# A change to a kernel

A Trainium2 kernel in Tile. Each change is traced through the code before it is run; then its result is given, and at the end why.

## The inputs

From the reference program:

~~~python
D_MODEL = 2048
BATCH = 1
SEQ = 512
DEPTH = 1
DEC_BATCH = 8
DEC_SEQ = 8
PAST_LEN = 4096
PAGE_SIZE = 128
LRU_WIDTH = D_MODEL // 2
SC_WIDTH = D_MODEL - LRU_WIDTH
LRU_HEADS = 16
LRU_HEAD_DIM = LRU_WIDTH // LRU_HEADS
LRU_CONV = 4
LRU_C = 8.0
SC_GROUPS = 16
SC_CONV = 3
IN_COLS = 2 * LRU_WIDTH + 3 * SC_WIDTH
PEER_HEADS = 8
N_KEYS = 128
N_EXPERTS = N_KEYS * N_KEYS
PEER_TOPK = 16
QUERY_DIM = 256
HALF_DIM = QUERY_DIM // 2
PEER_BLOCK = 128
EPS = 1e-6
kernel_name = "hymba_rglru_shortconv_peer_adaln_step"
_drawn_inputs = setup_inputs
def setup_inputs(seed: int = 0) -> dict:
    key = jax.random.key(seed)
    ks = jax.random.split(key, 32)
    f32 = jnp.float32
    nrm = lambda k, shape, s: jax.random.normal(k, shape, f32) * s
    d = D_MODEL
    a0 = jax.random.uniform(ks[20], (DEPTH, LRU_WIDTH), f32, 0.9, 0.999)
    sig = a0 ** (1.0 / LRU_C)
    return {
        "x_prompt": nrm(ks[0], (BATCH, SEQ, d), 1.0),
        "x_sample": nrm(ks[1], (DEC_BATCH, DEC_SEQ, d), 1.0),
        "c_prompt": nrm(ks[2], (BATCH, d), 1.0),
        "c_sample": nrm(ks[3], (DEC_BATCH, d), 1.0),
        "state_lru_h": nrm(ks[4], (DEPTH, DEC_BATCH, LRU_WIDTH), 0.5),
        "state_lru_conv": nrm(ks[5], (DEPTH, DEC_BATCH, LRU_CONV - 1, LRU_WIDTH), 1.0),
        "state_sconv": nrm(ks[6], (DEPTH, DEC_BATCH, SC_CONV - 1, SC_WIDTH), 1.0),
        "w_ada": nrm(ks[7], (DEPTH, d, 6 * d), 0.3 * d ** -0.5),
        "b_ada": nrm(ks[8], (DEPTH, 6 * d), 0.01),
        "norm1_g": 1.0 + nrm(ks[9], (DEPTH, d), 0.02),
        "norm2_g": 1.0 + nrm(ks[10], (DEPTH, d), 0.02),
        "w_in": nrm(ks[11], (DEPTH, d, IN_COLS), d ** -0.5),
        "lru_conv_w": nrm(ks[12], (DEPTH, LRU_CONV, LRU_WIDTH), LRU_CONV ** -0.5),
        "lru_conv_b": nrm(ks[13], (DEPTH, LRU_WIDTH), 0.01),
        "lru_wa": nrm(ks[14], (DEPTH, LRU_HEADS, LRU_HEAD_DIM, LRU_HEAD_DIM), LRU_HEAD_DIM ** -0.5),
        "lru_ba": nrm(ks[15], (DEPTH, LRU_WIDTH), 0.01),
        "lru_wx": nrm(ks[16], (DEPTH, LRU_HEADS, LRU_HEAD_DIM, LRU_HEAD_DIM), LRU_HEAD_DIM ** -0.5),
        "lru_bx": nrm(ks[17], (DEPTH, LRU_WIDTH), 0.01),
        "lru_lambda": jnp.log(sig / (1.0 - sig)),
        "sconv_w": nrm(ks[18], (DEPTH, SC_CONV, SC_WIDTH), SC_CONV ** -0.5),
        "gnorm_lru_g": 1.0 + nrm(ks[19], (DEPTH, LRU_WIDTH), 0.02),
        "gnorm_sc_g": 1.0 + nrm(ks[21], (DEPTH, SC_WIDTH), 0.02),
        "w_out": nrm(ks[22], (DEPTH, d, d), d ** -0.5),
        "peer_wq": nrm(ks[23], (DEPTH, d, PEER_HEADS * QUERY_DIM), d ** -0.5),
        "peer_sub_keys": nrm(ks[24], (DEPTH, 2, N_KEYS, HALF_DIM), HALF_DIM ** -0.5),
        "peer_u": nrm(ks[25], (DEPTH, N_EXPERTS, d), d ** -0.5),
        "peer_v": nrm(ks[26], (DEPTH, N_EXPERTS, d), 0.3),
        "final_g": 1.0 + nrm(ks[27], (d,), 0.02),
    }
def setup_inputs(seed=0):
    import zlib
    import numpy as np
    out = dict(_drawn_inputs(seed))
    spreads = {}
    factors = {'norm2_g': 42.897,
     'lru_ba': 30.896,
     'lru_bx': 8.0,
     'gnorm_lru_g': 92.943,
     'gnorm_sc_g': 87.816,
     'final_g': 22.396}
    for name, (base, spread) in spreads.items():
        noise = np.random.default_rng([zlib.crc32(name.encode()), seed]).standard_normal(out[name].shape)
        drawn = base * np.exp(spread * noise) if base else spread * noise
        out[name] = __import__('jax').numpy.asarray(drawn.astype(out[name].dtype))
    for name, factor in factors.items():
        out[name] = (out[name] * factor).astype(out[name].dtype)
    return out
~~~

## The kernel

This version passes the check below. Parts that the changes do not touch are left out, as marked.

~~~python
from contextlib import ExitStack
import concourse.bass as bass
from concourse import mybir
F32 = mybir.dt.float32
F32R = mybir.dt.float32r
I32 = mybir.dt.int32
U32 = mybir.dt.uint32
AF = mybir.ActivationFunctionType
ALU = mybir.AluOpType
AX = mybir.AxisListType
PSUM = bass.MemoryType.PSUM
DRAM = bass.MemoryType.DRAM
D = 2048
KD = 16
NP = 512
NB = 8
NS = 8
T = NP + NB * NS
# ... lines 19 to 21 left out
NCTX = 1 + NB
W = 1024
KW = 8
EPS = 1e-6
NEG = -3.0e38
NA = NP
# ... lines 28 to 31 left out
GROUPS = (8,) * 9 + (4,)
VQ = 4
VC = D // VQ
TC = 32
# ... lines 36 to 38 left out
RB = 5
RV = 7
ENDS = 1
LATE_K = 8
LATE = 1
PIECE = 5.5
BEHIND = 6.0
RATE = (1.0, 1.7)
PIECE_G = 6.3
HEADS_COUNTED = 4
# ... lines 49 to 55 stand in the diff
TK = 16
HD = 8
NPK = HD * TK
KM = 8
C_BADA = 0
C_N1 = 96
C_N2 = 112
C_CW = 128
C_CB = 160
C_BA = 168
# ... lines 66 to 73 left out
def build(ctx, tc, A, O, dbg=None):
    nc = tc.nc
    V, S, PE, G = nc.vector, nc.scalar, nc.tensor, nc.gpsimd
    const = ctx.enter_context(tc.tile_pool(name="const", bufs=1))
# ... lines 78 to 80 left out
    dr = ctx.enter_context(tc.tile_pool(name="dr", bufs=1, space=DRAM))
    def dump(name, ap):
        if dbg is not None and name in dbg:
            nc.sync.dma_start(dbg[name], ap)
    cols = const.tile([128, C_ALL], F32, name="cols")
    nc.sync.dma_start(cols, A["cols"])
# ... lines 87 to 94 left out
    ident = const.tile([128, 128], F32, name="ident")
    V.tensor_scalar(ident, iota, rowi, None, op0=ALU.is_equal)
    def top16_step(i, vals, idx, src):
        a = slice(0, 8) if i < 3 else slice(8, 16)
        if i in (0, 3):
            V.max(vals[:, a], src)
        elif i == 2:
            V.match_replace(src, vals[:, a], src, NEG)
        else:
            V.max_index(idx[:, a], vals[:, a], src)
# ... lines 105 to 116 left out
    def stream_w(src, nm, share=8):
        his, los = zip(*[half_w(src, nm, hf, share) for hf in range(2)])
        return his, los
# ... lines 120 to 122 left out
    def half_w(src, nm, hf, share=8):
        raw = ws.tile([128, 8, 128], F32, name=f"raw_{nm}_{hf}", tag="wraw", bufs=2)
        nc.sync.dma_start(raw, src[hf])
        return split_w(raw, nm, hf, share)
    def split_w(raw, nm, hf, share=8):
# ... lines 128 to 132 left out
    def mm3(outs, his, los, movs, ks=range(KD)):
# ... lines 134 to 150 left out
    x1d = dr.tile([128, KD, T], F32, name="x1d")
    h2d = dr.tile([NA, D], F32, name="h2d")
    mods = {}
    p1 = ExitStack()
    c1 = p1.enter_context(tc.tile_pool(name="c1", bufs=1))
    adap = p1.enter_context(tc.tile_pool(name="adap", bufs=1))
    big = p1.enter_context(tc.tile_pool(name="big", bufs=1))
    wk = p1.enter_context(tc.tile_pool(name="wk", bufs=1))
    p1p = ExitStack()
    pp = p1p.enter_context(tc.tile_pool(name="pp", bufs=2, space=PSUM))
    pst = p1p.enter_context(tc.tile_pool(name="pst", bufs=2, space=PSUM))
    pax = ExitStack()
    pa = pax.enter_context(tc.tile_pool(name="pa", bufs=1, space=PSUM))
    ct = c1.tile([128, KD, NCTX], F32, name="ct")
    nc.sync.dma_start(ct, A["ct"])
    cpad = c1.tile([128, KD, 32], F32, name="cpad")
    V.memset(cpad, 0.0)
    th = cpad[:, :, 0:NCTX]
    S.activation(th, ct, AF.Tanh, scale=0.5)
    V.tensor_scalar(th, th, 0.5, 0.5, op0=ALU.mult, op1=ALU.add)
    V.tensor_mul(th, th, ct)
    pms = {}
    wa_turn, wa_n = [0], [4]
    def wa_tile(shape, nm):
        wa_turn[0] += 1
        return adap.tile(shape, F32, name=nm, tag=f"wa{wa_turn[0] % wa_n[0]}")
    def ada_mm(j, hc, kq, stat=None):
        if kq == 0:
            pms[j, hc] = pa.tile([128, 512], F32, name=f"ada{j}_{hc}", tag="ada")
        acc = pms[j, hc]
        w = wa_tile([128, 4, 512], f"wa{j}_{hc}_{kq}")
        nc.sync.dma_start(w, A["w_ada"][kq * 512:(kq + 1) * 512, j * D + hc * 512:j * D + (hc + 1) * 512].rearrange(
            "(g p) c -> p g c", p=128) if stat is None else A[j][hc, kq])
        n = 32 if stat is None else NG
        for g in range(4):
            o = n * g % 128
            PE.matmul(acc[o:o + n, :], (cpad if stat is None else stat)[:, 4 * kq + g, :], w[:, g, :],
                      start=kq == 0 and n * g < 128, stop=kq == 3 and n * (3 - g) < 128)
        if kq == 3:
            pms[j, hc] = wk.tile([128, 512], F32, name=f"part{j}_{hc}", tag="part", bufs=1)
            with tc.high_priority():
                S.activation(pms[j, hc], acc, AF.Copy)
    def ada_out(j, hc):
        part = pms.pop((j, hc))
# ... lines 195 to 201 stand in the diff
        m = mods[j][:, 4 * hc:4 * hc + 4, :]
        def b(c):
            return col(c + 4 * hc, 4)[:, :, None].to_broadcast([128, 4, NCTX])
        V.tensor_tensor(m, pm, b(C_BADA + j * KD), op=ALU.add)
        if j in (1, 4):
            V.scalar_tensor_tensor(m, m, 1.0, b(C_N1 if j == 1 else C_N2), op0=ALU.add, op1=ALU.mult)
    def square_sum(src, k, st, nm):
        if k == 0:
            st.append(wk.tile([128, T], F32, name=f"sqa_{nm}", tag="R", bufs=1)[:, :NP])
            S.activation(st[0], src, AF.Square)
        else:
            sq = wk.tile([128, T], F32, name=f"sq_{nm}_{k}", tag="sq", bufs=2)[:, :NP]
            S.activation(sq, src, AF.Square)
            (G if k % 2 and k < 7 else V).tensor_add(st[0], st[0], sq)
    TB = [0, 128, 256, 384, T - 128]
    def norm_stats(st, n, nm, nb=QT):
        pc = (pst.tile([128, 512], F32, name=f"pc_{nm}", tag="st") if nb == QT else
              pa.tile([128, len(TB)], F32, name=f"pc_{nm}", tag="pm"))[:, :nb]
        for i, a in enumerate(TB[:nb]):
            PE.matmul(pc[:, i:i + 1], st[0][:, a:a + 128], ones[:, 0:1], start=True, stop=True)
        c = wk.tile([128, 3, len(TB)], F32, name=f"rc_{nm}", tag="rc", bufs=1)
        rstd(c[:, 0, :nb], pc, n, c[:, 1, :nb], c[:, 2, :nb])
        def spread():
            pr = [pst.tile([128, 512], F32, name=f"st_{nm}_{i}", tag="st") for i in range(1 + (nb > QT))]
            for i in range(4):
                PE.matmul(pr[0][:, i * 128:(i + 1) * 128], c[:, 0, i:i + 1].to_broadcast([128, 128]), ident,
# ... lines 228 to 230 left out
            PE.matmul(pr[1][:, :64], c[:, 0, 4:5].to_broadcast([128, 128]), ident[:, 64:], start=True, stop=True)
# ... lines 232 to 235 left out
    def split(hi, lo, src, eng=V):
        S.activation(hi, src, AF.Copy)
        eng.tensor_sub(lo, src, r32(hi))
    def ctx_b(m, k):
        if isinstance(k, slice):
            return m[:, k, 1:NCTX, None].to_broadcast([128, k.stop - k.start, NB, NS])
        return m[:, k, 1:NCTX, None].to_broadcast([128, NB, NS])
# ... lines 243 to 252 left out
    st = [wk.tile([128, T], F32, name="sqa_n1", tag="R", bufs=1)]
    sqb = wk.tile([128, T], F32, name="sqb_n1", tag="sqb", bufs=1)
    for k in range(KD):
        odd = k in (1, 3, 6, 9)
        sq = (st[0] if k == 0 else sqb if k == 1 else
              wk.tile([128, T], F32, name=f"sq_n1_{k}", tag="yg" if odd else "sq", bufs=2))
        S.activation(sq, x[:, k, :], AF.Square)
        if k > 1:
            acc = sqb if odd else st[0]
# ... lines 262 to 267 left out
    LX = 3 + NP
# ... lines 269 to 271 left out
    def early_tile(i, n, q):
        tag, bufs = EARLY[i][1][n], EARLY[i][2]
        return wk.tile([128, LX], F32, name=f"w{i + 1}{tag}{q}", tag=tag, bufs=bufs)[:, :512]
# ... lines 275 to 287 left out
    def first(e, i):
# ... lines 289 to 292 left out
        if e == 0 and i == 2:
            p_early.append(pst.tile([128, 512], F32, name="pp_y0", tag="st"))
# ... lines 295 to 299 left out
    def piece(j, e, h):
        if h == 0:
            pms[j, e] = pa.tile([128, 512], F32, name=f"ada{j}_{e}", tag="ada")
        acc = pms[j, e]
# ... lines 304 to 308 left out
        if h:
            pms[j, e] = wk.tile([128, 512], F32, name=f"part{j}_{e}", tag="part", bufs=1)
            S.activation(pms[j, e][:, :256], acc[:, :256], AF.Copy)
    def piece_out(j, e):
        part = pms.pop((j, e))
        pt = pa.tile([128, 4, 128], F32, name=f"pm{j}_{e}", tag="pm")[:, :2, :]
        for i in range(2):
            PE.transpose(pt[:, i, :], part[:, i * 128:(i + 1) * 128], ident)
        pm = wk.tile([128, 4, NCTX], F32, name=f"pms{j}_{e}", tag="pms", bufs=1)[:, :2, :]
        V.tensor_reduce(pm, pt.rearrange("p s (g n) -> p s n g", g=4)[:, :, :NCTX, :], axis=AX.X, op=ALU.add)
        if e == 0:
            mods[j] = c1.tile([128, KD, NCTX], F32, name=f"mod{j}")
# ... lines 321 to 330 left out
    def modulate2(e):
# ... lines 332 to 334 left out
        for k in (2 * e, 2 * e + 1):
            ms.append(wk.tile([128, T], F32, name=f"m_h_{k}", tag="sq", bufs=2)[:, :NP])
# ... lines 337 to 340 left out
        V.tensor_tensor(s4(m), s4(m), ctx_b(sh, kk), op=ALU.add)
# ... lines 342 to 345 left out
    for e in range(8):
# ... lines 347 to 354 left out
        if e == 0:
# ... lines 356 to 359 left out
            R = spread()
# ... lines 361 to 382 left out
    raw_x2 = [ws.tile([128, 8, 128], F32, name=f"raw_x2_{hf}", tag="wraw", bufs=2) for hf in range(2)]
    for hf in range(2):
        nc.sync.dma_start(raw_x2[hf], A["w_in"][2][hf])
    w_x2 = [split_w(raw_x2[0], "x2", 0)]
    first(6, 2)
    first(7, 0)
    w_x2.append(split_w(raw_x2[1], "x2", 1))
# ... lines 390 to 393 left out
    nc.sync.dma_start(h0, A["st_h"])
    cst = c1.tile([128, KW, NB, 3], F32, name="cst")
    nc.sync.dma_start(cst, A["st_c"])
    sst = c1.tile([128, KW, NB, 2], F32, name="sst")
    nc.sync.dma_start(sst, A["st_s"])
    gw = []
    for n in ("lru_wa", "lru_wx"):
        g = wk.tile([128, KW, 64], F32, name=f"g_{n}")
        nc.sync.dma_start(g, A[n])
        gw.append(g)
    hb = c1.tile([128, 16], F32, name="hb")
    V.tensor_scalar(hb, col(C_BA, 16), 0.5, None, op0=ALU.mult)
# ... lines 406 to 411 left out
    S.activation(t0, t0, AF.Exp, scale=-1.0)
    V.tensor_scalar(t1, t0, 2.0, None, op0=ALU.add)
# ... lines 414 to 417 left out
    for d in (15, 13, 11, 9, 7, 5, 3, 1):
        V.tensor_mul(t2, t2, t1)
        V.tensor_scalar(t2, t2, 1.0 / d, None, op0=ALU.add)
    V.tensor_mul(t2, t2, t0)
    V.tensor_scalar(sp, lam, -1.0, 0.0, op0=ALU.mult, op1=ALU.max)
    V.scalar_tensor_tensor(sp, t2, 2.0, sp, op0=ALU.mult, op1=ALU.add)
    m2sp = c1.tile([128, KW], F32, name="m2sp")
    V.tensor_scalar(m2sp, sp, -2.0, None, op0=ALU.mult)
    s_keys = wk.tile([128, 2, 128], F32, name="s_keys")
# ... lines 427 to 433 stand in the diff
        for f in pend:
            f()
# ... lines 436 to 441 stand in the diff
            if kq == 3:
                pend.append(lambda: out(j, hc))
                return True
        return not units
    def quad(n=0.25):
        credit[0] += pace[0] * n
        while credit[0] >= 1.0:
            credit[0] -= 1.0
            if aux():
                break
        if passes:
            rate[1] += rate[0] * n
            while rate[1] >= 1.0:
                rate[1] -= 1.0
# ... lines 456 to 466 stand in the diff
    LM = NP
    st_h = c1.tile([128, KW, NCTX], F32, name="o_st_h")
    st_c = c1.tile([128, KW, NCTX, 3], F32, name="o_st_c")
    st_s = c1.tile([128, KW, NCTX, 2], F32, name="o_st_s")
    hs = {}
    xcs = {}
    def wt(n, i, b=1):
        return wk.tile([128, LX], F32, name=f"{n}{i}", tag=n, bufs=b)
    def lru_conv(i, p):
        xp = wt("xp", i, 2)
        V.memset(xp[:, 0:3], 0.0)
        S.activation(xp[:, 3:3 + NP], p, AF.Copy)
        V.tensor_copy(st_c[:, i, 0, :], xp[:, NP:NP + 3])
        xc = wt("xc", i, 2)
        cw = lambda k: cols[:, C_CW + k * KW + i:C_CW + k * KW + i + 1]
        V.tensor_scalar(xc[:, :LN], xp[:, 0:LN], cw(0), cols[:, C_CB + i:C_CB + i + 1], op0=ALU.mult, op1=ALU.add)
        for k in range(1, 4):
            V.scalar_tensor_tensor(xc[:, :LN], xp[:, k:k + LN], cw(k), xc[:, :LN], op0=ALU.mult, op1=ALU.add)
        xcs[i] = xc
    gts = {}
    def lru_gate(i, j):
        xc = xcs[i]
        dst, g, hc = (wt("tr", i), gw[0], i) if j == 0 else (wt("ti", i), gw[1], KW + i)
        pg = pst.tile([128, 512], F32, name=f"pg{i}_{hc}", tag="st")
# ... lines 491 to 493 left out
        S.activation(dst[:, :LN], pg, AF.Tanh, scale=0.5, bias=hb[:, hc:hc + 1])
        gts[i, j] = dst
    def lru(i):
        xc = xcs.pop(i)
        tr, ti = gts.pop((i, 0)), gts.pop((i, 1))
        e = wt("e", i)
        a, u = tr, ti
        n = slice(0, LN)
        S.activation(tr[:, n], tr[:, n], AF.Tanh, scale=m2sp[:, i:i + 1], bias=m2sp[:, i:i + 1])
# ... lines 503 to 507 left out
        S.activation(e[:, n], e[:, n], AF.Sqrt, scale=-1.0)
        V.scalar_tensor_tensor(u[:, n], ti[:, n], 1.0, xc[:, n], op0=ALU.add, op1=ALU.mult)
        V.scalar_tensor_tensor(u[:, n], u[:, n], 0.5, e[:, n], op0=ALU.mult, op1=ALU.mult)
        h = wt("hs", i, 2)
        V.tensor_tensor_scan(h[:, n], a[:, n], u[:, n], 0.0, op0=ALU.mult, op1=ALU.add)
        V.tensor_copy(st_h[:, i, 0:1], h[:, NP - 1:NP])
        hs[i] = h
# ... lines 515 to 521 left out
    def sc_c(i, p):
        sc_t[i] = wk.tile([128, T], F32, name=f"scc{i}", tag="yg", bufs=2)[:, :NP]
        S.activation(sc_t[i], p, AF.Copy)
    def sc_x(i, p):
        cx = wt("xp", f"c{i}", 2)
        V.memset(cx[:, 0:2], 0.0)
        V.tensor_mul(cx[:, 2:2 + NP], p, sc_t[i])
        V.tensor_copy(st_s[:, i, 0, :], cx[:, NP:NP + 2])
        cv = wt("xc", f"c{i}", 2)
        w = lambda k: cols[:, C_SW + k * KW + i:C_SW + k * KW + i + 1]
        V.tensor_scalar(cv[:, :LM], cx[:, :LM], w(0), None, op0=ALU.mult)
        for k in range(1, 3):
            V.scalar_tensor_tensor(cv[:, :LM], cx[:, k:k + LM], w(k), cv[:, :LM], op0=ALU.mult, op1=ALU.add)
        sc_t[i] = cv[:, :LM]
    def sc_b(i, p):
        V.tensor_mul(o[:, KW + i, :], p, sc_t[i])
# ... lines 538 to 542 left out
    def turned_s(j, hc):
        part = pms.pop((j, hc))
        pt = pa.tile([128, 4, 128], F32, name=f"pm{j}_{hc}", tag="pm")
# ... lines 546 to 551 left out
    def s_x(g, j, hc):
        pt = turned_s(j, hc)
        ii = slice(4 * g, 4 * g + 4)
        xp = scr(0, 352).rearrange("p (i b w) -> p i b w", i=4, b=NB)
# ... lines 556 to 567 left out
        pg = pst.tile([128, 512], F32, name=f"spg{g}", tag="st")
# ... lines 569 to 579 left out
        S.activation(t, t, AF.Tanh, scale=0.5)
# ... lines 581 to 587 left out
        V.scalar_tensor_tensor(e, tr, 2.0, e, op0=ALU.mult, op1=ALU.mult)
        V.tensor_scalar(r9(a)[:, :, 1:], r8(e), 1.0, None, op0=ALU.add)
        V.scalar_tensor_tensor(e, e, 2.0, e, op0=ALU.add, op1=ALU.mult)
        S.activation(e, e, AF.Sqrt, scale=-1.0)
        V.scalar_tensor_tensor(ti, ti, 1.0, xc, op0=ALU.add, op1=ALU.mult)
# ... lines 593 to 595 left out
        V.tensor_tensor_scan(h, a, u, 0.0, op0=ALU.mult, op1=ALU.add)
# ... lines 597 to 632 left out
        pc = pa.tile([128, 4, 128], F32, name=f"pc_s{n}", tag="pm")[:, 0, :NG * n]
# ... lines 634 to 646 left out
        V.tensor_tensor(s4(t), s4(turned_s(j, hc)), ctx_b(mods[2], kk), op=ALU.mult)
# ... lines 648 to 652 left out
    def s_modulated():
        xs = samp["x"]
        V.tensor_tensor(xs, xs, scr(1152, NG)[:, None, :].to_broadcast([128, KD, NG]), op=ALU.mult)
        V.tensor_tensor(s4(xs), s4(xs), ctx_b(mods[4], slice(0, KD)), op=ALU.mult)
        V.tensor_tensor(s4(xs), s4(xs), ctx_b(mods[3], slice(0, KD)), op=ALU.add)
        samp["q"] = wk.tile([128, KD, NG], F32, name="s_q", tag="so", bufs=1)
        c = adap.tile([128, 2048], F32, name="s_choice", tag="wa3")
        at = [0]
# ... lines 661 to 680 left out
        pc = pst.tile([128, 512], F32, name=f"s_sc{j}", tag="st")
# ... lines 682 to 696 left out
    def s_resolve():
# ... lines 698 to 709 left out
        V.tensor_scalar(u, a, 8.0, 16.0, op0=ALU.mult, op1=ALU.add)
        V.scalar_tensor_tensor(t, a, 16.0, u, op0=ALU.mult, op1=ALU.min)
        V.tensor_scalar(u, a, 2.0, 46.0, op0=ALU.mult, op1=ALU.add)
        V.tensor_tensor(t, t, u, op=ALU.min)
# ... lines 714 to 725 left out
        V.tensor_reduce(sm, t, axis=AX.X, op=ALU.add)
        V.reciprocal(sm, sm)
        V.tensor_tensor(s_gwt.rearrange("p (h k) -> p h k", h=4), t, sm[:, :, None].to_broadcast([128, 4, TK]), op=ALU.mult)
    def s_passes():
        pax.close()
        h = hTx.enter_context(tc.tile_pool(name="s_hT", bufs=1, space=PSUM)).tile([128, D], F32, name="s_hT")
        for k in range(KD):
            for o_ in (0, NG):
                PE.matmul(h[o_:o_ + NG, k * 128:(k + 1) * 128], samp["x"][:, k, :], ident, start=True, stop=True)
        held = {}
        def fetch(j):
# ... lines 737 to 754 stand in the diff
        units.extend((j, hc, kq, lambda: samp[stat], out) for kq in range(4))
    samp["h"] = s_h
    ada(2, 0, 2)
    for f, g, hc in ((s_x, 0, 0), (s_x, 1, 1), (s_y, 0, 2), (s_y, 1, 3), (s_c, 0, 6), (s_s, 0, 8), (s_b, 0, 4), (s_c, 1, 7), (s_s, 1, 9), (s_b, 1, 5)):
        sam("w_in_s", hc, "h", lambda j, hc, f=f, g=g: f(g, j, hc))
    for hc in range(1, 4):
        ada(2, hc)
    for hc in range(4):
        sam("w_out_s", hc, "o", s_out)
    for j in (4, 3):
        for hc in range(4):
            ada(j, hc)
    ada(5, 0)
# ... lines 768 to 778 stand in the diff
    for i in range(KW):
# ... lines 780 to 797 stand in the diff
    st0, st = [], []
    for i in range(KW):
# ... lines 800 to 812 stand in the diff
    for k in range(KW):
        split(hv[0][:, k, :], hv[1][:, k, :], o[:, k, :], G if k % 2 else V)
    def out_half(k, hf, cut=None):
        hi, lo = half_w(A["w_out"][k], f"o{k}", hf)
        ks = range(8 * hf, 8 * hf + 8)
        for part in (ks[:cut], ks[cut:]) if cut else (ks,):
            mm3([p_out[k]], (hi, hi), (lo, lo), movs, part)
            yield
    p_out = [pp.tile([128, 512], F32, name=f"pp_o{k}", tag="pp") for k in range(2)]
    list(out_half(0, 0))
    spread = norm_stats(st, W, "g1")
    rest_o = out_half(1, 0, 5)
    next(rest_o)
    R = spread()
# ... lines 827 to 833 left out
    dump("o", o)
    x1 = big.tile([128, KD, NP], F32, name="x1", tag="big")
    st = []
    g1 = mods[2]
    q_pre = []
    def preload_q():
        for i in range(2):
            raw, hi, lo = (wt(n, f"q0{i}", b)[:, :512] for n, b in (("tr", 1), (("ti", 1), ("xc", 2))[i], (("e", 1), ("xc", 2))[i]))
            nc.sync.dma_start(raw, A["wq"][0][0][:, 4 * i:4 * i + 4, :].rearrange("p k c -> p (k c)"))
# ... lines 843 to 867 stand in the diff
            for w, pick in ((wh, 0), (wh, 1), (wl, 0)):
                PE.matmul(out, w, halves[i][pick](k), start=k == 0 and w is wh and pick == 0, stop=k == KD - 1 and w is wl)
# ... lines 870 to 876 stand in the diff
    xk = wk.tile([128, T], F32, name=f"xk{k}", tag="yg", bufs=2)[:, :NP]
    nc.sync.dma_start(xk, A["xt"][:, k, :NP])
    w_o = lambda k: (his[k // 8][:, k % 8, :], los[k // 8][:, k % 8, :])
    sq = wk.tile([128, T], F32, name="sq_n2_last", tag="sq", bufs=2)[:, :NP]
    rc = wk.tile([128, 3, len(TB)], F32, name="rc_n2", tag="rc", bufs=1)
    idr = wk.tile([128, 512], F32, name="idr", tag="part", bufs=1)[:, :128].bitcast(F32R)
    V.tensor_copy(idr, ident)
    def sums(pc, blocks):
        for i in blocks:
            PE.matmul(pc[:, i:i + 1], st[0][:, TB[i]:TB[i] + 128], ones[:, 0:1], start=True, stop=True)
    def rstd_part(pc, z):
        rstd(rc[:, 0, z], pc[:, z], D, rc[:, 1, z], rc[:, 2, z])
    def spread_part(pr, blocks):
        for j, i in enumerate(blocks):
            PE.matmul(pr[:, j * 128:(j + 1) * 128], rc[:, 0, i:i + 1].to_broadcast([128, 128]), ident, start=True, stop=True)
    span = ((0, HT), (HT, NP))
    held = {}
    def scaled(i, k, R):
        a, b = span[i]
        m = held[i, k] = wt(("hs", "xp")[k // 2 % 2], f"m_h2_{i}_{k}", 2)[:, :b - a]
        V.tensor_mul(m, x1[:, k, a:b], R)
        S.activation(hv[0][:, k, a:b], m, AF.Identity, bias=mods[3][:, k, 0:1])
    def rest(i, k):
        a, b = span[i]
        V.scalar_tensor_tensor(hv[1][:, k, a:b], held.pop((i, k)), mods[3][:, k, 0:1], r32(hv[0][:, k, a:b]), op0=ALU.add, op1=ALU.subtract)
    at = {}
    def mods_to(i, k, R):
        while at.get(i, 0) <= k:
            n = at.setdefault(i, 0)
# ... lines 906 to 909 left out
            at[i] += 1
    part_mm(p[0][:, :HT], 0, w_o, range(KD))
    V.scalar_tensor_tensor(x1[:, k, :HT], p[0][:, :HT], g1[:, k, 0:1], xk[:, :HT], op0=ALU.mult, op1=ALU.add)
    S.activation(sq[:, :HT], x1[:, k, :HT], AF.Square)
# ... lines 914 to 922 left out
    S.activation(w_second[0], raw, AF.Copy)
    V.tensor_sub(w_second[1], raw, r32(w_second[0]))
    RA = wk.tile([128, T], F32, name="RA", tag="yg", bufs=2)[:, :HT]
    S.activation(RA, pr[:, :HT], AF.Copy)
# ... lines 927 to 932 left out
    psum = {}
    class Held:
        def tile(self, shape, dt, name, tag, bufs):
            pool, t = {"u0": (pp, "pp"), "u1": (pp, "pp"), "g": (pst, "st"), "wide": (wide2, "wide")}[tag]
            return pool.tile(shape, dt, name=name, tag=t)
# ... lines 938 to 941 left out
    def pbank(tag, nm, bufs):
        if tag == "u":
            u_turn[0] += 1
            tag, bufs = f"u{u_turn[0] % 2}", 1
        return psum["p"].tile([128, 512], F32, name=nm, tag=tag, bufs=bufs)
# ... lines 947 to 955 left out
    def q_load(j):
        if j < len(parts_q):
            h, p, hf = parts_q[j]
            qraw[j] = ws.tile([128, 8, 128], F32, name=f"raw_q{h}{p}_{hf}", tag="wraw", bufs=2)
            nc.sync.dma_start(qraw[j], A["wq"][2 * h + p][hf])
    def q_conv(j):
        if j < len(parts_q):
            h, p, hf = parts_q[j]
# ... lines 964 to 971 left out
    def turned(i, q, wide=None):
        wide = wide or pair_banks(f"wide{q}_{i}")
        for b in range(2):
            for k in range(4):
                for z in range(2):
                    c0 = (2 * i + b) * 128
# ... lines 978 to 981 left out
    def stored(i, q, wide):
# ... lines 983 to 985 left out
        for b in range(2):
            c0 = (2 * i + b) * 128
# ... lines 988 to 1040 left out
    V.tensor_scalar(iota1, iota, 1.0, None, op0=ALU.add)
# ... lines 1042 to 1055 left out
    V.tensor_scalar(words, words, rowi, pw, op0=ALU.is_le, op1=ALU.mult)
# ... lines 1057 to 1075 left out
    rq = p2q.enter_context(tc.tile_pool(name="rq", bufs=1))
# ... lines 1077 to 1079 left out
    def score(h, z):
        c0 = tiles[z]
# ... lines 1082 to 1123 left out
        V.tensor_scalar(u, a, 8.0, 16.0, op0=ALU.mult, op1=ALU.add)
        V.scalar_tensor_tensor(t, a, 16.0, u, op0=ALU.mult, op1=ALU.min)
        V.tensor_scalar(u, a, 2.0, 46.0, op0=ALU.mult, op1=ALU.add)
        V.tensor_tensor(t, t, u, op=ALU.min)
# ... lines 1128 to 1150 left out
        for _ in gen:
# ... lines 1152 to 1158 left out
    for i, (_, _, c) in enumerate(GT):
# ... lines 1160 to 1163 left out
    row_log, slots_now, held_by = [], [RB], {}
# ... lines 1165 to 1167 left out
    def new_row(nm):
        s_ = free_slot()
        if s_ is None:
            s_ = min(range(slots_now[0]), key=lambda x: held_by[x])
        k = held_by[s_] = len(row_log)
        row_log.append(False)
        return (gp if s_ < RB else pools["vx"]).tile([128, D], F32, name=nm, tag=f"row{s_}", bufs=1), k
# ... lines 1175 to 1179 left out
        row_log[k] = True
# ... lines 1181 to 1185 left out
    b0 = 0
# ... lines 1187 to 1229 left out
    at = {"l": 0, "c": 0}
# ... lines 1231 to 1257 left out
        V.tensor_scalar(low, iota, rowi, None, op0=ALU.is_lt)
# ... lines 1259 to 1291 left out
    clock = {"pe": 0.0, "dve": 4.0}
# ... lines 1293 to 1295 left out
    def weave(steps, n):
        for i, _ in enumerate(steps):
            if i % 2 and cand_left and next(cand_left[0], "end") == "end":
                cand_left.pop(0)
            if i + 1 == n:
                break
    def dve_jobs(until):
        while clock["dve"] <= until:
            if picks:
                h, s_, z = picks.pop(0)
                st_ = choose_steps(h, s_, z)
                weave(st_, 11)
                while cand_left:
                    run(cand_left.pop(0))
                cand_left.append(st_)
                dur = 3.75
                if (h, z) == (HEADS_COUNTED - 1, QT - 1):
                    chain_at[0] = max(clock["dve"], clock["pe"]) + dur + 1.5
            elif cand_left:
                run(cand_left.pop(0))
                dur = 1.0
            elif fill:
                g = fill[0]
                if next(g, "end") == "end":
                    fill.pop(0)
# ... lines 1321 to 1323 left out
            clock["dve"] = max(clock["dve"], clock["pe"]) + dur
    def dve_now(job, dur):
        job()
        clock["dve"] = max(clock["dve"], clock["pe"]) + dur
    def slot():
        if todo_s and len(picks) < 3:
            h, z = todo_s.pop(0)
            picks.append((h, score(h, z), z))
            if h == HEADS_COUNTED - 1 and z == QT - 1:
                fill.extend(resolve(i, 0) for i in range(QT))
            clock["pe"] += 0.3
        if chain and chain_at[0] is not None and clock["pe"] >= chain_at[0]:
            on_pe, on_dve, dur = chain.pop(0)
            on_pe()
            dve_now(on_dve, dur)
# ... lines 1339 to 1348 stand in the diff
            if e == 3:
                q_conv(2 * n + 2)
                if n == len(seq) - 1:
                    ahead(1, 0)
            if (n, e) == (0, 5):
                norms_square()
            if (n, e) == (1, 5):
                norms_sum()
                dve_now(norms_power, 1.0)
            if e == 4 and p == 0 and 1 < h <= RB + 1:
# ... lines 1359 to 1363 left out
    assert not todo_s and not chain
    while picks or cand_left or fill:
        dve_jobs(clock["dve"])
# ... lines 1367 to 1370 left out
    def count():
        m = nd["m"] = rt.tile([128, 3, QT], F32, name="nd_m")
        fc = rq.tile([128, 2, NA], F32, name="flags", tag="oh", bufs=2)
        fl, code = fc[:, 0, :], fc[:, 1, :]
        tm = rq.tile([128, 2, NA], F32, name="flags_t", tag="oh", bufs=2)
# ... lines 1376 to 1378 left out
        V.tensor_scalar(t1.bitcast(I32), t1.bitcast(I32), 15, None, op0=ALU.bitwise_and)
# ... lines 1380 to 1386 left out
        V.tensor_tensor(t0.bitcast(I32), t0.bitcast(I32), t1.bitcast(I32), op=ALU.logical_shift_right)
        V.tensor_scalar(t0.bitcast(I32), t0.bitcast(I32), 1, None, op0=ALU.bitwise_and)
        V.tensor_copy(fl, t0.bitcast(I32))
        V.scalar_tensor_tensor(code, i1, 128.0, i2, op0=ALU.mult, op1=ALU.add)
        V.scalar_tensor_tensor(code, code, 1.0, fl, op0=ALU.add, op1=ALU.mult)
# ... lines 1392 to 1400 left out
        for _ in range(2):
            yield None
    def sort():
# ... lines 1404 to 1413 left out
        pt = pbank("g", "tokp", 2)
# ... lines 1415 to 1430 left out
        pt = pbank("g", "tokq", 2)
# ... lines 1432 to 1468 left out
    def slots(i):
        p0, n, c = GT[i]
        R = Rs.pop(i)
# ... lines 1472 to 1502 left out
    fetches, uses = [], []
    h_fetch = set()
    dots = {0: s_dots}
    after = []
    def flush(n):
        while after and after[0][0] <= n:
            after.pop(0)[1]()
    def gather_u(i):
        p0, n, c = GT[i]
        held, st = {}, {}
# ... lines 1513 to 1521 left out
        def fetch(j):
            held[j] = new_row(f"u{i}_{j}")
            take(held[j][0], A["u"], rows_i[i][:, j:j + 1])
# ... lines 1525 to 1537 left out
    def gather_v(i, a0=0, c=None):
        c = c or GT[i][2]
        n = GT[i][1]
        held, st = {}, {}
        def fetch(j):
            held[j] = new_row(f"v{i}_{j}")
            take(held[j][0], A["v"], rows_i[i][:, j:j + 1])
        def add(j):
            r, a = held.pop(j)
            row_log[a] = True
            if j == a0 and a0:
                st["a"] = psum["p"].tile([128, D], F32, name=f"accB{i}_{a0}", tag="hT", bufs=1)
                old, b = held.pop("old")
                V.scalar_tensor_tensor(st["a"], r, dots[i][:, j:j + 1], old, op0=ALU.mult, op1=ALU.add)
                row_log[b] = True
                return
            if j == 0:
                S.activation(dots[i], dots[i], AF.Gelu_apprx_tanh)
                V.tensor_mul(dots[i], dots[i], gwt[i])
                st["a"] = psum["p"].tile([128, D], F32, name=f"accB{i}", tag="hT", bufs=1)
# ... lines 1558 to 1563 left out
            row_log[a] = False
            if not i:
                after.append([gu[0] + 2, lambda: G.dma_start(accs, r)])
                after.append([gu[0] + 6, lambda: row_log.__setitem__(a, True)])
# ... lines 1568 to 1571 left out
            for o in range(0, 128, n):
                after.append([gu[0] + 4 + 4 * (o > 0), lambda o=o: out(o)])
            after.append([gu[0] + 3 + 4 * (128 // n), lambda: row_log.__setitem__(a, True)])
        def fetch_old():
            held["old"] = new_row("accs_old")
            G.dma_start(held["old"][0], accs)
        if a0:
            fetches.append(fetch_old)
            uses.append(lambda: None)
        for j in range(a0, c):
            fetches.append(lambda j=j: fetch(j))
            uses.append(lambda j=j: add(j))
    VO = ((0,) if SPLIT_S else ()) + (3, 1, 2, 4, 5)
    bound = {}
    for i in range(len(GT)):
        if i:
            gather_u(i)
        else:
            gather_v(0, 0, SPLIT_S)
        bound[i] = len(uses)
    ready = [bound[0]]
    NU = len(uses)
# ... lines 1594 to 1599 stand in the diff
            fetch_to(min(len(fetches), gu[0] + (RB - 1 if slots_now[0] == RB else RV - 2), lim))
            uses[gu[0]]()
            gu[0] += 1
            flush(gu[0])
    def fetch_to(n):
        while gf[0] < n and row_free():
            fetches[gf[0]]()
            gf[0] += 1
    def load_group(sg):
        acts[sg] = ep.tile([128, SG, NA], F32, name=f"actr{sg}", tag="actr", bufs=1)
# ... lines 1610 to 1613 left out
    def weigh(sg):
        a = acts[sg].rearrange("p i (c t) -> p i c t", t=TC)
        V.tensor_tensor(a, a, gsb.pop(sg).rearrange("p c (i t) -> p i c t", t=TC), op=ALU.mult)
    kept = []
    def weigh_kept(j):
        if j == 0:
            acts[1] = ep.tile([128, SG, NA], F32, name="actr1", tag="actr", bufs=1)
        g = gsb[1] if j < SG - 1 else gsb.pop(1)
        V.tensor_tensor(acts[1][:, j, :].rearrange("p (c t) -> p c t", t=TC),
                        kept.pop(0).rearrange("p (c t) -> p c t", t=TC),
                        g[:, :, j * TC:(j + 1) * TC], op=ALU.mult)
    def halve(sg, part, a=0, b=SG):
# ... lines 1626 to 1629 left out
        if part == 0:
            S.activation(hi, acts[sg][:, a:b, :], AF.Copy)
# ... lines 1632 to 1636 left out
    g2 = mods[5]
    fin = {}
    mids = {}
    def mid(n):
        for f in mids.pop(n, ()):
            f()
        if R1 is not None and gk and n % 2 == 0:
            g_eight(n)
    def u_half(n, i, c):
        hi, lo = parts.pop(n)
        if c == 0:
            fin["pu"] = pbank("u", f"pu{i}", 2)
# ... lines 1649 to 1663 left out
    def v_column(n, gi, q, bl, first, last, kq):
# ... lines 1665 to 1668 left out
        end = gi == len(GROUPS) - 1
# ... lines 1670 to 1722 left out
    def token_norm(sq, n, nm, pool, banks):
# ... lines 1724 to 1733 left out
        R = fin["t"][2] if nm == "a" else pool.tile([128, n], F32, name=f"Rf{nm}")
# ... lines 1735 to 1737 left out
    def finish_b():
# ... lines 1739 to 1757 left out
        R = yield from token_norm(sqs, NG, "b", vp, (ph[:, 1024:1536], ph[:, 1536:2048]))
# ... lines 1759 to 1763 left out
    def choice():
# ... lines 1765 to 1790 left out
        itp = p2.enter_context(tc.tile_pool(name="itp", bufs=1, side="right"))
        for j in range(3):
            it.append(itp.tile([128, NA], F32, name=f"it{j}"))
        for i in range(QT):
            if i == 2:
                yield None
            pt = pbank("g", f"ptr{i}", 2)
# ... lines 1798 to 1804 left out
        with tc.tile_pool(name="rsort", bufs=1, side="right") as pools["rsort"]:
# ... lines 1806 to 1826 left out
        for out, src, j in ((ops, gk["o"], 1), (wr, gk["w"], 0)):
# ... lines 1828 to 1841 left out
    def g_out(b, pg):
        c, b0 = divmod(b, TC // 4)
# ... lines 1844 to 1862 left out
    spare, due_g = -BEHIND, 0.0
    R1 = R2 = None
# ... lines 1865 to 1879 left out
    for n in range(NU2):
        _, i, c = stream[n]
        ahead(n + 3, n + 2)
        spare += PIECE if R1 is None else PIECE_G
        scaled = gm[2]
        if R1 is not None:
# ... lines 1886 to 1894 left out
            while n > R1 + 5 and gm[2] < min(gm[4], scaled + 4):
# ... lines 1896 to 1898 left out
        even, waits = R2 is not None, False
        while spare > 0 and R2 is None:
            cost = next(steps1 if R1 is None else steps2, "end")
            if cost == "end":
                if R1 is None:
                    R1 = n
# ... lines 1905 to 1907 left out
            if cost is None:
                waits = True
                break
            spare -= cost
        if not even:
            if since is None and ready[0]:
                since = n
            if since is not None and n == since + 1:
                fetch_to(RB - 1)
            if R1 is not None and n > R1 + 1 and gf[0] in h_fetch and gf[0] <= gu[0] + 2:
                fetch_to(gf[0] + 1)
# ... lines 1919 to 1925 stand in the diff
                spare = min(spare, 3.0)
            G0 = gu[0]
        else:
            gather_to(G0 + (NU + EARLY_V - G0) * (n - R2 - (1 - EASE) * max(0, n - E0)) / (EASE * (NU2 - 1) + (1 - EASE) * E0 - R2))
        if n == E0:
            assert not pair and not stg
            put(len(puts))
            p2.close()
            epx = ctx.enter_context(ExitStack())
# ... lines 1935 to 1954 left out
    vp = ctx.enter_context(tc.tile_pool(name="vp", bufs=1, side="right"))
    acc = vp.tile([128, KD, NA], F32, name="acc")
# ... lines 1957 to 1959 left out
    gather_to(NV0)
# ... lines 1961 to 1968 left out
    for sg in range(2, L // SG):
# ... lines 1970 to 1972 left out
        assert h_ >= free and h_ >= hi_at + 13, (sg, h_, free, hi_at)
        jobs.setdefault(max(hi_at, 2), []).append(lambda sg=sg: load_weights(sg))
        jobs.setdefault(hi_at + 4, []).append(lambda sg=sg: load_group(sg))
# ... lines 1976 to 1981 left out
        for kq in range(KD // VQ):
# ... lines 1983 to 2000 left out
        for kq in range(KD // VQ):
# ... lines 2002 to 2035 left out
    R = drive(token_norm(fin["sq"], NA, "a", vp, banks))
# ... lines 2037 to 2047 left out
    with tc.If(any_ > 0), tc.tile_pool(name="fb", bufs=1) as fp:
        io1 = fp.tile([128, 128], F32, name="f_io1")
        V.tensor_scalar(io1, iota, 1.0, None, op0=ALU.add)
# ... lines 2051 to 2091 left out
        for k in range(KD):
# ... lines 2093 to 2095 left out
            xk = fp.tile([128, NA], F32, name=f"f_x{k}", tag="x", bufs=2)
# ... lines 2097 to 2104 left out
        R = drive(token_norm(sqs, NA, "f", fp, norm_banks("f")))
# ... lines 2106 to 2108 left out
def layout(inp):
# ... lines 2110 to 2113 left out
    def wt(w):
        return c(w.reshape(2, KD // 2, 128, -1, 128).transpose(3, 0, 2, 1, 4))
# ... lines 2116 to 2157 left out
def kernel(**inputs):
# ... lines 2159 to 2164 left out
    A = {n: nc.dram_tensor(n, a.shape, mybir.dt.from_np(a.dtype), kind="ExternalInput").ap()
# ... lines 2166 to 2171 left out
~~~

## The check

Each version is built for the chip and then run in the instruction-level simulator with its race detector on. The run must end, and the outputs must be finite and agree with the reference within bounds. A version can fail by a data race, a semaphore race, a deadlock, NaN or inf, wrong values, a read of memory that it has not written, or a refusal by the build. The simulator fills memory that was never written with NaN and refuses most reads of bytes that still belong to an earlier tile. Tile gives a tile its slot at its first write; tiles of one tag take their slots in the order in which the code first writes them, while other ready work may be reordered; a deadlock over slots is found when the kernel is built.

## Change 1, to the kernel above

~~~diff
--- before.py
+++ after.py
@@ -49,7 +49,7 @@
 LAG = 3
 PAIRS = 8
 EARLY_V = 0
-SPLIT_S = 40
+SPLIT_S = 32
 EASE = 0.7
 HB = 4
 SB = 10
@@ -195,7 +195,9 @@
         pt = pa.tile([128, 4, 128], F32, name=f"pm{j}_{hc}", tag="pm")
         for s in range(4):
             PE.transpose(pt[:, s, :], part[:, s * 128:(s + 1) * 128], ident)
-        pm = wk.tile([128, 4, NCTX], F32, name=f"pms{j}_{hc}", tag="pms", bufs=1)
+        ada_end(j, hc, pt, wk)
+    def ada_end(j, hc, pt, pool):
+        pm = pool.tile([128, 4, NCTX], F32, name=f"pms{j}_{hc}", tag="pms", bufs=1)
         V.tensor_reduce(pm, pt.rearrange("p s (g n) -> p s n g", g=4)[:, :, :NCTX, :], axis=AX.X, op=ALU.add)
         if hc == 0:
             mods[j] = (const if j == 5 else c1).tile([128, KD, NCTX], F32, name=f"mod{j}")
@@ -427,7 +429,7 @@
     nc.sync.dma_start(s_keys, A["keys"])
     o = big.tile([128, KD, NP], F32, name="o", tag="big")
     units, pend = [], []
-    pace, credit = [4.0], [0.0]
+    pace, credit = [6.0], [0.0]
     passes, rate = [], [0.0, 0.0]
     hTx = ExitStack()
     def aux():
@@ -436,6 +438,9 @@
         pend.clear()
         while units and callable(units[0]):
             units.pop(0)()
+        if units and units[0] is None:
+            units.pop(0)
+            return True
         if units:
             j, hc, kq, stat, out = units.pop(0)
             ada_mm(j, hc, kq, stat and stat())
@@ -456,11 +461,22 @@
                 if next(passes[0], "end") == "end":
                     passes.clear()
                     break
-    def project(src, nm, w=None):
-        his, los = zip(*w) if w else stream_w(src, nm)
+    def w_of(nm):
+        return A["w_out"][int(nm[1:])] if nm[0] == "o" else A["w_in"][{"x": 0, "y": 8, "b": 16, "c": 24, "s": 32}[nm[0]] + int(nm[1:])]
+    turns = [f"{a}{i + b}" for i in range(6) for a, b in (("x", 2), ("y", 1))] + ["y7", "c0", "s0", "b0"]
+    turns += [f"{a}{i}" for i in range(1, KW) for a in "csb"] + [""] + [f"o{k}" for k in range(2, KD)]
+    begun = {}
+    def begin(nm):
+        if nm:
+            begun[nm] = half_w(w_of(nm), nm, 0)
+    def project(nm, w=None):
+        w = w or [begun.pop(nm, None) or half_w(w_of(nm), nm, 0), half_w(w_of(nm), nm, 1)]
+        his, los = zip(*w)
         p = pp.tile([128, 512], F32, name=f"pp_{nm}", tag="pp")
         for q in range(2):
             mm3([p], his, los, movs, range(8 * q, 8 * q + 8))
+            if q:
+                begin(turns[turns.index(nm) + 1])
             quad(0.5)
         return p
     LN = NP
@@ -737,18 +753,17 @@
             if j < NPK // 2:
                 held[j] = adap.tile([128, D], F32, name=f"s_u{j}", tag=f"wa{j % 4}")
                 take(held[j], A["u"], s_rows[:, j:j + 1])
-        for j in range(3):
+        for j in range(2):
             fetch(j)
         yield
         for j in range(NPK // 2):
-            fetch(j + 3)
+            fetch(j + 2)
             r = held.pop(j)
             V.scalar_tensor_tensor(r, r, 1.0, h, op0=ALU.mult, op1=ALU.mult, accum_out=s_dots[:, j:j + 1])
             yield
     def s_begin():
         passes.append(s_passes())
-        rate[0] = 2.2
-        pace[0] = 2.0
+        rate[0] = 2.8
     def ada(j, hc, a=0):
         units.extend((j, hc, kq, None, ada_out) for kq in range(a, 4))
     def sam(j, hc, stat, out):
@@ -768,11 +783,9 @@
     units.insert(len(units) - 3, s_modulated)
     for hc in range(4):
         sam("wq_s", hc, "x", s_query)
-    for hc in range(1, 4):
-        ada(5, hc)
-        if hc == 1:
-            units.insert(len(units) - 1, s_resolve)
-    units.append(s_begin)
+    units += [None, s_resolve, s_begin]
+    cpd = dr.tile([128, KD, 32], F32, name="cpd")
+    nc.sync.dma_start(cpd, cpad)
     gate_act(0, p_early[2])
     lru_conv(0, p_early[0])
     px = p_early[1]
@@ -780,18 +793,18 @@
         if i + 1 < KW:
             lru_conv(i + 1, px)
         if i + 2 < KW:
-            px = project(A["w_in"][i + 2], f"x{i + 2}", None if i else w_x2)
+            px = project(f"x{i + 2}", None if i else w_x2)
         if i != KW - 2:
             lru_gate(i, 0)
         if i + 1 < KW:
-            py = project(A["w_in"][KW + i + 1], f"y{i + 1}")
+            py = project(f"y{i + 1}")
             gate_act(i + 1, py)
         else:
             sc_c(0, pc0)
-            ps0 = project(A["w_in"][32], "s0")
+            ps0 = project("s0")
         if i == KW - 2:
             lru_gate(i, 0)
-            pc0 = project(A["w_in"][24], "c0")
+            pc0 = project("c0")
         lru_gate(i, 1)
         lru(i)
         gate(i)
@@ -800,13 +813,13 @@
         square_sum(o[:, i, :], i, st0, "g0")
     for i in range(KW):
         if i:
-            sc_c(i, project(A["w_in"][24 + i], f"c{i}"))
-        sc_x(i, project(A["w_in"][32 + i], f"s{i}") if i else ps0)
+            sc_c(i, project(f"c{i}"))
+        sc_x(i, project(f"s{i}") if i else ps0)
         if i == 1:
             R = spread()
             for k in range(KW):
                 normed(k, R)
-        sc_b(i, project(A["w_in"][16 + i], f"b{i}"))
+        sc_b(i, project(f"b{i}"))
         if i == 0:
             spread = norm_stats(st0, W, "g0")
         square_sum(o[:, KW + i, :], i, st, "g1")
@@ -843,25 +856,26 @@
             S.activation(hi.bitcast(F32R), raw, AF.Copy)
             G.tensor_sub(lo.bitcast(F32R), raw, hi)
             q_pre.append([x.bitcast(F32R).rearrange("p (k c) -> p k c", c=128) for x in (hi, lo)])
+    rate[0] = 1.8
     for k in range(KD - 1):
         if k == KD - 3:
             preload_q()
         if k < 2:
             list(out_half(k, 1))
+            if k:
+                begin("o2")
             quad(0.5)
             p = p_out[k]
         else:
-            p = project(A["w_out"][k], f"o{k}")
+            p = project(f"o{k}")
         xk = wk.tile([128, T], F32, name=f"xk{k}", tag="yg", bufs=2)[:, :NP]
         nc.sync.dma_start(xk, A["xt"][:, k, :NP])
-        V.scalar_tensor_tensor(x1[:, k, :], p, g1[:, k, 0:1], xk, op0=ALU.mult, op1=ALU.add)
-        nc.sync.dma_start(x1d[:, k, :NP], x1[:, k, :])
-        square_sum(x1[:, k, :], k, st, "n2")
-        S.activation(x1[:, k, :], x1[:, k, :], AF.Copy, scale=mods[4][:, k, 0:1])
-    assert not units and not pend
-    for f in passes:
-        for _ in f:
-            pass
+        xn = wt(("xp", "hs")[k % 2], f"n{k}", 2)[:, :NP]
+        V.scalar_tensor_tensor(xn, p, g1[:, k, 0:1], xk, op0=ALU.mult, op1=ALU.add)
+        square_sum(xn, k, st, "n2")
+        S.activation(x1[:, k, :], xn, AF.Copy, scale=mods[4][:, k, 0:1])
+        nc.scalar.dma_start(x1d[:, k, :NP], xn)
+    assert not units and not pend and (not passes or next(passes[0], "end") == "end")
     def part_mm(out, i, wts, ks):
         for k in ks:
             wh, wl = wts(k)
@@ -870,7 +884,7 @@
     va = ExitStack()
     va.enter_context(tc.manual_schedule(engines={mybir.EngineType.DVE, mybir.EngineType.Activation}))
     k = KD - 1
-    his, los = zip(*[half_w(A["w_out"][k], f"o{k}", hf, 8 - 8 * hf) for hf in range(2)])
+    his, los = zip(begun.pop(f"o{k}"), half_w(A["w_out"][k], f"o{k}", 1, 0))
     raw = ws.tile([128, 8, 128], F32, name="raw_q00_1", tag="wraw", bufs=2)
     nc.sync.dma_start(raw, A["wq"][0][1])
     p = [pp.tile([128, 512], F32, name=f"pp_o{k}{i}", tag="pp") for i in range(2)]
@@ -1339,10 +1353,46 @@
             chain_at[0] = clock["dve"] + 3.0
         dve_jobs(clock["pe"] + 2.5)
         clock["pe"] += 1.57
+    cq = rq.tile([128, KD, 32], F32, name="cq")
+    nc.sync.dma_start(cq, cpd)
+    m5, m5w = {}, {}
+    def m5_load(a):
+        if 0 <= a < 12:
+            hc, kq = 1 + a // 4, a % 4
+            r, m5w[a, 0] = new_row(f"w5_{a}")
+            m5w[a] = r.rearrange("p (g c) -> p g c", g=4), m5w.pop((a, 0))
+            nc.sync.dma_start(m5w[a][0], A["w_ada"][kq * 512:(kq + 1) * 512, 5 * D + hc * 512:5 * D + (hc + 1) * 512].rearrange(
+                "(g p) c -> p g c", p=128))
+    def m5_out(hc):
+        pt = pbank("u", f"pm5_{hc}", 2).rearrange("p (s c) -> p s c", s=4)
+        for s in range(4):
+            PE.transpose(pt[:, s, :], m5[hc][:, s * 128:(s + 1) * 128], ident)
+        dve_now(lambda: ada_end(5, hc, pt, rq), 0.8)
+    def m5_step(a):
+        if 0 <= a <= 12 and a % 4 == 0:
+            if a:
+                m5_out(a // 4)
+            if a < 12:
+                m5["acc"] = pbank("u", f"ada5_{a // 4}", 2)
+        if 0 <= a < 12:
+            hc, kq = 1 + a // 4, a % 4
+            w, r = m5w.pop(a)
+            for g in range(4):
+                PE.matmul(m5["acc"][32 * g:32 * g + 32, :], cq[:, 4 * kq + g, :], w[:, g, :], start=kq == 0 and g == 0,
+                          stop=kq == 3 and g == 3)
+            row_log[r] = True
+            clock["pe"] += 1.0
+            if kq == 3:
+                m5[hc] = rq.tile([128, 512], F32, name=f"part5_{hc}", tag="part5", bufs=1)
+                S.activation(m5[hc], m5["acc"], AF.Copy)
     query_out(0, 0, pq0)
+    m5_load(0)
     for n, (h, p) in enumerate(seq):
         pq = query_banks(h, p)
         for e in range(8):
+            if e == 6:
+                m5_step(n - 1)
+                m5_load(n + 1)
             his, los = ([x[i] for x in (qpart[2 * n], qpart.get(2 * n + 1, (None, None)))] for i in range(2))
             mm3([pq], his, los, movs, range(2 * e, 2 * e + 2))
             slot()
@@ -1594,6 +1644,13 @@
     for i in VO:
         gather_v(i, 0 if i else SPLIT_S)
     gf, gu = [0], [0]
+    def gather_early(n, lim):
+        at = gu[0]
+        fetch_to(min(len(fetches), at + RB, lim))
+        while gu[0] < min(int(n), lim, gf[0], at + 2):
+            uses[gu[0]]()
+            gu[0] += 1
+            flush(gu[0])
     def gather_to(n, lim=1 << 30):
         n = min(int(n), lim)
         while gu[0] < min(n, len(uses)):
@@ -1919,7 +1976,7 @@
             if since is not None and n > since + 2:
                 due_g += RATE[R1 is not None] + (0.7 if waits and spare > 4.5 else 0.0)
             g0 = gu[0]
-            gather_to(due_g, ready[0])
+            (gather_to if R1 is not None else gather_early)(due_g, ready[0])
             due_g = min(due_g, gu[0] + 1.0)
             spare -= 2.4 * (gu[0] - g0)
             if waits:
~~~

### Trace

1. The diff, in order:
- `SPLIT_S` goes from 40 to 32.
- `ada_out` is cut in two; `ada_end(j, hc, pt, pool)` takes the pool for tag `pms`.
- `pace` goes to 6.0, and `aux` accepts a `None` unit.
- `project` takes a name. `turns`, `begun` and `begin` load half 0 of the next weight early (tag `wraw`, bufs 2).
- `s_passes` prefetches 2 rows, not 3. `s_begin` sets only `rate[0]` = 2.8.
- `ada(5, 1..3)` leaves the unit list; `None, s_resolve, s_begin` end it. DRAM tile `cpd` receives `cpad`.
- The output projection writes `xn` (tags `xp`/`hs`), then a scaled copy to `x1`, and stores from the scalar queue.
- The last `w_out` half 0 comes from `begun`.
- `cq`, `m5_load`, `m5_out` and `m5_step` do modulation 5 inside the query loop, with row slots and `u` banks.
- `gather_early` is added and used before `R1`.

2. Do the names in `turns` follow the calls? The comprehension gives x2,y1,x3,y2,...,x7,y6, then y7,c0,s0,b0, then c1,s1,b1 to b7, "", o2 to o15. The loop calls x2,y1 at i=0, x7,y6 at i=5, y7,c0 at i=6, s0 at i=7, then b0,c1,s1,b1. These agree. After b7, `begin("")` does nothing, and `begin("o2")` follows o1. Project o14 begins o15, which `begun.pop(f"o{k}")` takes at k=15. `w_of("s0")` is `w_in[32]`, `w_of("c0")` is `w_in[24]` and `w_of("b0")` is `w_in[16]`, the old indices. Each half 0 is popped once. Closed.

3. Does `None` upset `aux`? It is popped before the tuple unpack. The `pend` callback of the last `s_query` runs at the start of that same call. The next call pops `s_resolve` and `s_begin`, both callable. With `units` empty nothing unpacks. `s_passes` closes `pax` only after those callbacks, and modulation 5 no longer needs `pa` beyond hc=0. Order holds.

4. Do the passes end before the assertion? The units are 2+40+12+16+32+4+16 = 122. Each project gives 2·0.5·6 = 6 credits and there are 37 before the output phase, so about 21 projects suffice if breaks only carry credit over. About 16 projects at 2.8 give 45 steps; output steps give 0.9 twice for k=0,1 and 1.8 for the 13 others, about 25. One yield plus 64 is 65, and `next` may consume the end. 70 against 66 is near, but enough by this count; the left-out lines of the loop do not change the rates as far as printed.

5. Output projection: `xn` is written by the Vector engine, then read by `square_sum`, by the scaled copy and by the DMA. The tags `xp` and `hs` have 2 buffers of `LX` = 515 columns and 512 are used. `nc.scalar.dma_start` is a legal issuer, and `xn` is a tracked tile, so its slot is released after the store. The old code stored `x1` before scaling it in place; the new code keeps both values apart. `preload_q` uses tags tr, ti, xc and e, none of them shared. Nothing is wrong here.

6. Does `fetch(j + 2)` meet a held slot? Slots are `wa{j % 4}`; row j is popped and last read at step j, and `s_choice` on `wa3` is first displaced by row 3, fetched at step 1 after `s_resolve`. Fine.

7. `cpd` is written whole from `cpad` (128×16×32), and `cq` reads the same shape from the same tile, so Tile orders the DMAs. `m5_load(0)` runs before the loop; at n, e=6, `m5_step(n-1)` precedes `m5_load(n+1)`. At n=0 the step does nothing and row 1 loads. At n=1, a=0 is consumed and row 2 loads. At n=13, a=12 only calls `m5_out(3)`. `row_log[r] = True` frees each row. Two are held at a time; the lines under `if e == 4 and p == 0` that may touch rows are left out.

8. `m5_out`: at a=4, `m5[1]` was set at a=3 with hc=1, and `ada_end(5, 1, ...)` writes `mods[5][:, 4:8, :]`. `mods[5]` was made at hc=0 in `const`. The reduction shape `p s (g n)` with g=4 and n=32 needs four quadrants of 32 partitions, each holding its own partial sum. So all four quadrants of the accumulator matter.

9. How does that accumulator start? The line is `PE.matmul(m5["acc"][32 * g:32 * g + 32, :], ..., start=kq == 0 and g == 0, ...)`. At kq=0, g=0 it starts on partitions 0-31. At g=1, partitions 32-63, start is False; g=2 and g=3 likewise. In `ada_mm` with n=32, `start=kq == 0 and n * g < 128` evaluates 0, 32, 64, 96 < 128: true for all four. The new form differs. The Trainium skill (PSUM page) states that a first matmul clears the written bits over the whole bank times only the 32-partition quadrants it writes, and that a matmul without the flag adds where the bit is set. So g=0 clears quadrant 0 and leaves quadrants 1 to 3.

10. Could those bits be clear anyway? `acc` comes from `pbank("u", ...)`, 512 columns on u0 or u1 (through `Held`, the `pp` pool). `pp` banks took full 128-partition, 512-column projections such as `pp_o*`, and part of the final one; the same skill page says such writes set the bits, and that Vector and Scalar accesses never clear them. No memset or other start on quadrants 1 to 3 of `acc` is printed between `pbank` and the matmuls. Releasing a tile changes no bit. At a=4 and a=8 the bank has again been used, for instance by transposes or earlier accumulations. The partial sums of g=1,2,3 are therefore added to old finite contents, such as projection results.

11. Effect: `S.activation(m5[hc], m5["acc"], AF.Copy)` copies all 128 partitions, the transpose and reduce add the four groups, and `mods[5]` is wrong within columns 512 to 2047. `g2 = mods[5]` gates the expert output, so part of that gate is off by amounts comparable to the data, which reaches the final output. The values are finite, since the old contents are real results.

12. `gather_early`: it fetches up to `at + RB` only while `row_free()`, and uses only rows below `gf[0]`, at most two per call. `SPLIT_S` = 32 moves `bound[0]` and the later start together. No fault shows.

13. Ranking: the missing starts on quadrants 1 to 3 occur on every schedule, as TensorE writes land in order and the flags are fixed. Less certain are the left-out row lines and the near count of step 4. A simulator that treats the accumulate as a read of an earlier tile could stop sooner, but the written-bits rule points to stale addition. The forecast is finite, wrong outputs.

Verdict before the run: it gives wrong values (chance of passing: 8 in 100).

### Result

The version read memory that it had not written, or went out of bounds.

~~~text
RuntimeError: Attempt to read data for psum tensor ada5_0_7522 (id: 205) accessed memory that's potentially conflicting with
  - qa000_6814 (line 951, 
~~~

## Trying a fix

Step 9 found it. The message's `ada5_0_7522` (id 205) is the first `m5["acc"]`; without `start`, groups 1 to 3 accumulate into bytes still belonging to `qa000_6814` (line 951, where the message is cut). Each quadrant needs its own start, as `ada_mm` gives.

~~~diff
--- before.py
+++ after.py
@@ -1379,6 +1379,6 @@
             w, r = m5w.pop(a)
             for g in range(4):
-                PE.matmul(m5["acc"][32 * g:32 * g + 32, :], cq[:, 4 * kq + g, :], w[:, g, :], start=kq == 0 and g == 0,
-                          stop=kq == 3 and g == 3)
+                PE.matmul(m5["acc"][32 * g:32 * g + 32, :], cq[:, 4 * kq + g, :], w[:, g, :], start=kq == 0,
+                          stop=kq == 3)
             row_log[r] = True
             clock["pe"] += 1.0
~~~

At kq=0 all four groups now start, each clearing and overwriting its own 32-partition quadrant; kq=1 to 3 add to that. The four partial sums are therefore written before `S.activation` reads them. No tile, slot or instruction count changes, and the build had already ended, so the assertions and slots held. What remains is a fault later in the run, hidden by the early stop, perhaps in `gather_early` or the row slots. Chance of passing: 85 in 100.

The patched version passed the check.

The run confirms the repair: the refused read is gone, the rest of the run shows no second fault, and the outputs agree with the reference; the patched version was not run on a chip. The patch cures the fault, adds no order and gives up nothing of the change. The run does not test the `start` edit without the `stop` edit.

## Why change 1 failed

By the PSUM skill page, written bits are cleared only in the quadrants a starting matmul writes; elsewhere set bits make a matmul add, which here is a read of the earlier tile's bytes. Before the change, `ada_mm` did this work with a start per quadrant. A chip would be harmed: it raises no error and, where the bits are set, adds old contents into column blocks of `mods[5]` (not run).

The trace in hindsight. Steps 9 and 10 reached the cause. For the forecast of this run, the wrong turn is in steps 11 and 13: "The values are finite, since the old contents are real results" and "A simulator that treats the accumulate as a read of an earlier tile could stop sooner, but the written-bits rule points to stale addition". The written-bits rule and the refusal of an earlier tile's bytes were treated as rivals, but where the bits are set the matmul adds, and the simulator counts that add as a read. The refusal comes before any output is compared, so the forecast should have been a refused read, not wrong values.

Step 10 also gave projections such as `pp_o*` as the old owner. The printed `query_out(0, 0, pq0)`, ahead of `m5_step`, pointed to a query result as a nearer candidate. The recounts of 122 units, 37 projections and about 70 steps against 66 hold, and the patched version showed no second fault.

To carry over. When an accumulation is split over 32-partition quadrants of one reused PSUM bank, check that each quadrant's first matmul has its own start. If it has none, the bits are set and the bytes still belong to an earlier tile, count that matmul as a read of the earlier tile, which this simulator refuses before any value is compared.
